# A change to a kernel

A Trainium2 kernel in raw Bass. Each change is traced through the code before it is run; then its result is given, and at the end why.

## The inputs

From the reference program:

~~~python
D_MODEL = 2048
BATCH = 1
SEQ = 128
DEPTH = 1
DEC_BATCH = 1
DEC_SEQ = 512
PAST_LEN = 256
GRID_W = 64
N_HEADS = 16
Q_LORA = 512
KV_LORA = 256
D_NOPE = 128
D_ROPE = 64
D_V = 128
ROPE_FREQS = D_ROPE // 4
ROPE_BASE = 10000.0
Q_BLOCK = 128
GM_WIDTH = 2048
GM_GROUPS = 8
GM_GC = GM_WIDTH // GM_GROUPS
CHUNK = 128
N_EXPERTS = 16
D_FF_EXPERT = D_MODEL // 2
EC_FACTOR = 2
IN_SPLITS = (Q_LORA, KV_LORA, D_ROPE, GM_WIDTH, GM_WIDTH, D_MODEL, D_MODEL)
IN_WIDTH = sum(IN_SPLITS)
EPS = 1e-6
kernel_name = "hybrid_mla_gmlp_ec_diffusion_step"
_drawn_inputs = setup_inputs
def setup_inputs(seed: int = 0) -> dict:
    key = jax.random.key(seed)
    ks = jax.random.split(key, 32)
    f = jnp.float32
    nrm = lambda k, shape, s: jax.random.normal(k, shape, f) * s
    L, D, H = DEPTH, D_MODEL, N_HEADS
    return {
        'x_prompt': nrm(ks[0], (BATCH, SEQ, D), 1.0),
        'x_sample': nrm(ks[1], (DEC_BATCH, DEC_SEQ, D), 1.0),
        'c': nrm(ks[2], (DEC_BATCH, D), 1.0),
        'cache_ckv': nrm(ks[3], (DEC_BATCH, L, PAST_LEN, KV_LORA), 1.0),
        'cache_krope': nrm(ks[4], (DEC_BATCH, L, PAST_LEN, D_ROPE), 1.0),
        'c_ctx': nrm(ks[5], (D,), 1.0),
        'g_attn': 1.0 + nrm(ks[6], (L, D), 0.02),
        'g_ffn': 1.0 + nrm(ks[7], (L, D), 0.02),
        'w_ada': nrm(ks[8], (L, D, 6 * D), 0.5 * D ** -0.5),
        'b_ada': nrm(ks[9], (L, 6 * D), 0.02),
        'w_in': nrm(ks[10], (L, D, IN_WIDTH), D ** -0.5),
        'g_qa': 1.0 + nrm(ks[11], (L, Q_LORA), 0.02),
        'w_qb': nrm(ks[12], (L, Q_LORA, H * (D_NOPE + D_ROPE)), Q_LORA ** -0.5),
        'g_kv': 1.0 + nrm(ks[13], (L, KV_LORA), 0.02),
        'w_uk': nrm(ks[14], (L, KV_LORA, H, D_NOPE), KV_LORA ** -0.5),
        'w_uv': nrm(ks[15], (L, KV_LORA, H, D_V), KV_LORA ** -0.5),
        'w_o_mla': nrm(ks[16], (L, H * D_V, D), (H * D_V) ** -0.5),
        'g_sgu': 1.0 + nrm(ks[17], (L, GM_WIDTH), 0.02),
        'w_s': nrm(ks[18], (L, GM_GROUPS, CHUNK, CHUNK), CHUNK ** -0.5),
        'b_s': 1.0 + nrm(ks[19], (L, GM_GROUPS, CHUNK), 0.02),
        'w_o_gm': nrm(ks[20], (L, GM_WIDTH, D), GM_WIDTH ** -0.5),
        'w_out': nrm(ks[21], (L, D, D), D ** -0.5),
        'w_router': nrm(ks[22], (L, D, N_EXPERTS), D ** -0.5),
        'w_e1': nrm(ks[23], (L, N_EXPERTS, D, D_FF_EXPERT), D ** -0.5),
        'w_e3': nrm(ks[24], (L, N_EXPERTS, D, D_FF_EXPERT), D ** -0.5),
        'w_e2': nrm(ks[25], (L, N_EXPERTS, D_FF_EXPERT, D), D_FF_EXPERT ** -0.5),
        'g_final': 1.0 + nrm(ks[26], (D,), 0.02),
    }
def setup_inputs(seed=0):
    import zlib
    import numpy as np
    out = dict(_drawn_inputs(seed))
    spreads = {}
    factors = {'cache_ckv': 8.0,
     'cache_krope': 8.0,
     'g_attn': 2.893,
     'g_ffn': 8.0,
     'g_qa': 8.0,
     'w_qb': 2.703,
     'g_kv': 2.708,
     'w_uk': 3.105,
     'g_sgu': 8.0,
     'b_s': 8.0,
     'g_final': 2.896}
    for name, (base, spread) in spreads.items():
        noise = np.random.default_rng([zlib.crc32(name.encode()), seed]).standard_normal(out[name].shape)
        drawn = base * np.exp(spread * noise) if base else spread * noise
        out[name] = __import__('jax').numpy.asarray(drawn.astype(out[name].dtype))
    for name, factor in factors.items():
        out[name] = (out[name] * factor).astype(out[name].dtype)
    return out
~~~

## The kernel

This version passes the check below. Parts that the changes do not touch are left out, as marked.

~~~python
from contextlib import ExitStack
import numpy as np
import concourse.bass as bass
from concourse import mybir
ALU = mybir.AluOpType
ACT = mybir.ActivationFunctionType
AX = mybir.AxisListType
F32 = mybir.dt.float32
F32R = mybir.dt.float32r
U32 = mybir.dt.uint32
P = 128
D = 2048
KT = D // P
N_CTX, N_LAT = 128, 512
N_TOK = N_CTX + N_LAT
TT = N_TOK // P
N_PAST = 256
Q_LORA, KV_LORA, D_ROPE = 512, 256, 64
# ... lines 19 to 22 left out
KVR = KV_LORA + D_ROPE
GROUPS, GC = 8, D // 8
EXPERTS, D_FF = 16, D // 2
CAP_LAT, CAP_CTX = 2 * N_LAT // EXPERTS, 2 * N_CTX // EXPERTS
SLOTS = CAP_LAT + CAP_CTX
NC = 512
# ... lines 29 to 40 left out
        self.landed = landed
        self.hi, self.split, self.used = sem(f"{name}_hi"), sem(f"{name}_split"), sem(f"{name}_used")
        self.n_stage, self.n_w = n_stage, n_w
class Map:
    def __init__(self, nc, at):
        self.nc, self.at = nc, at
    def new(self, name, shape, dtype):
        size = 4 * int(np.prod(shape[1:]))
        t = self.nc.alloc_sbuf_tensor_at(name, list(shape), dtype, offset=self.at)
        self.at += (size + 31) // 32 * 32
        assert self.at <= SBUF_TO, (name, self.at)
        return t
def phase_semaphores(ctx, nc, M):
    made = []
    ctx.callback(lambda: M.finished.append(made))
    def sem(name):
        made.append(nc.alloc_semaphore(name))
        return made[-1]
# ... lines 59 to 62 left out
def load_piece(sp, st, n, slot, dst, src):
    sp.wait_ge(st.split, n + 1)
    sp.dma_start(dst, src).then_inc(st.landed[slot], 16)
def piece_hi(act, st, n, slot, uses, dst, src):
    act.wait_ge(st.landed[slot], 16 * uses)
    act.wait_ge(st.used, n + 1)
    act.activation(dst, src, ACT.Copy).then_inc(st.hi, 1)
def piece_lo(dve, st, n, dst, src, hi):
    dve.wait_ge(st.hi, n + 1)
    dve.tensor_tensor(dst, src, hi.bitcast(F32), ALU.subtract).then_inc(st.split, 1)
# ... lines 73 to 76 left out
def pool_wait(pool, sem, value, passed):
    pool.wait_ge(sem, value)
    pool.sem_inc(passed, 1)
def x_tile(I, t):
    return I["x_prompt"][0] if t == 0 else I["x_sample"][0, bass.ts(t - 1, P), :]
def dense_piece(pe, st, n, g, wslot, W, x_hi, x_lo, acc, acc_ready, acc_free, evacuated, width=NC):
# ... lines 83 to 92 left out
    ins.then_inc(st.used, 1)
def wait_acc(engine, st, acc_ready, c, t):
    if t < TT - 1:
        engine.wait_ge(acc_ready, (TT - 1) * c + t + 1)
    else:
        engine.wait_ge(st.used, st.n_w + KG * c + KG)
A1 = 8
def phase_front(nc, M, I, W, O):
    m = Map(nc, M.phase_at)
    hT_at = m.at
    M.hT_hi = m.new("hT_hi", [P, KT, N_TOK], F32R)
    M.hT_lo = m.new("hT_lo", [P, KT, N_TOK], F32R)
    M.hT_end = m.at
    half = 4 * (KT // 2) * N_TOK
    raw = Map(nc, hT_at + half)
    x_row = [raw.new(f"x_row{b}", [P, D], F32) for b in range(2)]
    raw = Map(nc, hT_at + 3 * half)
# ... lines 110 to 115 left out
    M.qk_at = m.at
# ... lines 117 to 132 left out
    M.qaT_hi, M.qaT_lo = (m.new(f"qaT_{h}", [P, KG, N_TOK], F32R) for h in ("hi", "lo"))
    m.at = kr_at
    M.krT_hi, M.krT_lo = (m.new(f"krT_{h}", [P, N_KEY], F32R) for h in ("hi", "lo"))
# ... lines 136 to 141 left out
    m.at = kr_at + 2 * 4 * N_KEY
# ... lines 143 to 157 left out
    M.hw_raw = Map(nc, W.at).new("hw_raw", [P, 2, HW_ALL], F32)
    first = Map(nc, M.phase_at)
    M.ckvT = first.new("ckvT", [P, 2, N_KEY], F32)
    M.ckvT_hi, M.ckvT_lo = (first.new(f"ckvT_{h}", [P, 2, N_KEY], F32R) for h in ("hi", "lo"))
    M.hw_in, M.kv_full, M.kv_in = [M.pool_sem("hw_in0"), M.pool_sem("hw_in1")], M.pool_sem("kv_full_in"), M.pool_sem("kv_in")
# ... lines 163 to 170 left out
    with ExitStack() as ctx:
        sem = phase_semaphores(ctx, nc, M)
        ps = [ctx.enter_context(nc.psum_tensor(f"i_ps{b}", [P, NC], F32)) for b in range(8)]
# ... lines 174 to 182 left out
        x_mod, h_hi, h_lo = sem("x_mod"), sem("h_hi"), sem("h_lo")
# ... lines 184 to 192 left out
        M.front_stored = [(st_sem[t], 16 * n_stores(N_CH)) for t in range(TT)] + [(mod_out, 64 * BLOCKS)]
        q_sq, q_var, q_std, q_inv, q_hat, q_tr, q_hi, q_lo = (sem(f"q_{n}") for n in ("sq", "var", "std", "inv", "hat", "tr", "hi", "lo"))
        k_sq, k_var, k_std, k_inv, k_hat, k_tr, k_hi, k_lo = (sem(f"k_{n}") for n in ("sq", "var", "std", "inv", "hat", "tr", "hi", "lo"))
        rot_part, rot = sem("k_rot_part"), sem("k_rot")
        g_sq, g_sum, g_var, g_std, g_inv, g_hat, g_mm, g_mix, g_tr, g_ev = (
            sem(f"gm_{n}") for n in ("sq", "sum", "var", "std", "inv", "hat", "mm", "mix", "tr", "ev"))
# ... lines 199 to 208 left out
        def _(sp):
            def load_x(t):
                if t >= 3:
                    sp.wait_ge(x_tr, 4 * (t - 2))
                sp.dma_start(x_row[t % 3][:], x_tile(I, t)).then_inc(x_in[t % 3], 16)
            def load_ada(n):
                if n >= 4:
                    sp.wait_ge(a_used, n - 3)
                sp.dma_start(W.stage[:, n % 4, :], I["w_ada1"][n // A1, n % A1]).then_inc(a_in[n % 4], 16)
# ... lines 218 to 223 left out
            def load_ada2(n):
# ... lines 225 to 228 left out
                sp.dma_start(W.stage[:, n % 2, :], I["w_ada2"][n // KT, n % KT]).then_inc(b_landed[n % 2], 16)
# ... lines 230 to 261 left out
        def _(pool):
            pool.memset(M.ident[:], 0.0).then_inc(ident0, 1)
# ... lines 264 to 296 left out
            pool.wait_ge(h_lo, KT)
            pool.dma_start(bias2[:], I["b_ada2"][0]).then_inc(b_in, 16)
            for dst, src in ((g_q[:], I["g_qa"].to_broadcast((P, Q_LORA))), (g_kv[:], I["g_kv"].to_broadcast((P, KV_LORA))),
                             (table[:], I["rope_rows"].rearrange("(t p) n -> p t n", p=P))):
                pool.dma_start(dst, src).then_inc(consts, 16)
# ... lines 302 to 307 left out
            pool.dma_start(O["new_ckv"][0, 0], ev[:, 0, 0:KV_LORA]).then_inc(ctx_out, 16)
# ... lines 309 to 339 left out
            for dst, src in ((M.krT_hi, M.kvT_hi_d[:, 2, :]), (M.krT_lo, M.kvT_lo_d[:, 2, :])):
                pool.dma_start(dst[:], src).then_inc(back_in, 16)
            for dst, src in ((M.qaT_hi, M.qaT_hi_d), (M.qaT_lo, M.qaT_lo_d)):
                for t in range(TT):
                    pool.dma_start(dst[:, :, bass.ts(t, P)], src[t].rearrange("p (j n) -> p j n", j=KG)).then_inc(back_in, 16)
# ... lines 345 to 356 left out
        def _(act):
            def norm(t):
# ... lines 359 to 363 left out
                act.activation(st[:, 2, t:t + 1], st[:, 1, t:t + 1], ACT.Sqrt).then_inc(x_std, 1)
            def turned(t):
                for q in range(2):
                    act.wait_ge(x_tr, 4 * t + q + 1)
                    act.activation(xT[:, 4 * q:4 * q + 4, bass.ts(t, P)], ps[q][:].rearrange("p (j n) -> p j n", j=4),
                                   ACT.Copy).then_inc(ev_act, 1)
            def rows(g):
# ... lines 371 to 373 left out
                act.activation(mod_rows[:], ps[5 + g % 2][:, 0:2 * P], ACT.Copy).then_inc(a_rows, 1)
            def modulated(g):
                for k in range(KG * g, KG * g + KG):
                    act.wait_ge(x_mod, 2 * k + 2)
                    act.activation(M.hT_hi[:, k, :], xT[:, k, :], ACT.Copy).then_inc(h_hi, 1)
            def dense_hi(n):
# ... lines 380 to 382 left out
                act.activation(w_piece(W.hi, n), draw[n % 2][:, 0:KG * WIDTH[n // KG]], ACT.Copy).then_inc(d_hi, 1)
# ... lines 384 to 400 left out
            def q_turned():
                for t in range(TT):
# ... lines 403 to 405 left out
                    act.activation(stg[t % 2][0][:], ps[6 + t % 2][:], ACT.Copy).then_inc(q_hi, 1)
            def k_turned():
                for t in range(KEYT):
# ... lines 409 to 417 left out
                    act.activation(stg[b][0][:, 0:3 * P], ps[6 + b][:, 0:3 * P] if t < TT else past[:, t - TT, :], ACT.Copy).then_inc(k_hi, 1)
            def gm_turned(i):
                for t in range(TT):
# ... lines 421 to 424 left out
                    act.activation(gmT[:, t], ps[6 + n % 2][:].rearrange("p (j n) -> p j n", j=KG), ACT.Copy).then_inc(g_ev, 1)
            def root(var, std, stats):
                act.wait_ge(var, 1)
                act.activation(stats[:, 2, :], stats[:, 1, :], ACT.Sqrt).then_inc(std, 1)
# ... lines 429 to 432 left out
            act.activation(c_st[:, :, 0:2], csil[:].rearrange("p s t -> p t s"), ACT.Copy).then_inc(c_ok, 1)
# ... lines 434 to 462 left out
        def _(dve):
# ... lines 464 to 492 left out
            def modulated(g):
                for k in range(KG * g, KG * g + KG):
                    dve.wait_ge(h_hi, k + 1)
                    dve.tensor_tensor(M.hT_lo[:, k, :], xT[:, k, :], M.hT_hi[:, k, :].bitcast(F32), ALU.subtract).then_inc(h_lo, 1)
# ... lines 497 to 518 left out
            def squares(done, n, src, dst):
                if n:
                    dve.wait_ge(done, n)
                dve.scalar_tensor_tensor(junk[:, 0:src.shape[-1]], src, 1.0, src, ALU.mult, ALU.mult, accum_out=dst).then_inc(done, 1)
            def inverse(std, inv, stats):
                dve.wait_ge(std, 1)
                dve.reciprocal(stats[:, 3, :], stats[:, 2, :]).then_inc(inv, 1)
                dve.wait_ge(inv, 1)
# ... lines 527 to 540 left out
            def k_norm():
# ... lines 542 to 547 left out
                raw = ev[:, :, KV_LORA:KVR]
                dve.tensor_tensor(kr_cos[:], raw, table[:, :, 0:D_ROPE], ALU.mult).then_inc(rot_part, 1)
# ... lines 550 to 632 left out
        def _(pe):
# ... lines 634 to 660 left out
            def dense(c, g, t):
# ... lines 662 to 666 left out
                for j in range(KG):
                    k = KG * g + j
                    if c == 0 and t == 0:
                        pe.wait_ge(h_lo, k + 1)
# ... lines 671 to 676 left out
            def sum_rows(b):
                pe.wait_ge(b_acc, 2 * KT * (b + 1))
# ... lines 679 to 695 left out
            def k_turn(t):
# ... lines 697 to 704 left out
                pe.transpose(ps[6 + t % 2][:, 2 * P:3 * P], kr[:, t, :], M.ident[:]).then_inc(k_tr, 1)
# ... lines 706 to 776 left out
def phase_heads(nc, M, I, W):
    m = Map(nc, W.at + 4 * 2 * HW_ALL)
    raw = M.hw_raw
# ... lines 780 to 789 left out
    M.x_raw_at = M.phase_at + 4 * (2 * KT + KG) * N_TOK
    M.x_raw = Map(nc, M.x_raw_at).new("xT_raw", [P, 2, KG, N_TOK], F32)
    M.proj_w_in, M.proj_x_in = [M.pool_sem(f"proj_w_in{b}") for b in range(4)], [M.pool_sem(f"proj_x_in{b}") for b in range(2)]
# ... lines 793 to 804 left out
    with ExitStack() as ctx:
        sem = phase_semaphores(ctx, nc, M)
        pair = [ctx.enter_context(nc.psum_tensor(f"h_ps{b}", [P, 2, NC], F32)) for b in range(4)]
# ... lines 808 to 814 left out
        M.o_out = o_out
# ... lines 816 to 832 left out
        def cols(u):
            return slice(2 * (u % 2), 2 * (u % 2) + 1)
        @block.sync
        def _(sp):
# ... lines 837 to 842 left out
            for a in range(HEADS):
                if a + 3 < HEADS:
                    next_head(a + 3)
                if a == HEADS - 2:
                    sp.wait_ge(pv, HEADS)
                    for n in range(KG):
                        sp.dma_start(W.stage[:, n, :], I["w_o_gm"][0, n]).then_inc(M.proj_w_in[n], 16)
# ... lines 850 to 857 left out
        def _(act):
            def weights(n):
# ... lines 860 to 864 left out
                act.activation(part_hi[:, b, 0:split_width(n)], raw[:, b, 0:split_width(n)], ACT.Copy).then_inc(w_hi, 1)
            def evac_qn(n):
                act.wait_ge(pq, n + 1)
                act.activation(qn[n % 2][0][:].rearrange("p (c n) -> p c n", c=2), pair[0][:, :, 0:N_TOK // 2], ACT.Copy).then_inc(e_hi, 1)
            def evac_qr(n):
                act.wait_ge(rot_sum, 2 * (n // 2) + 2)
                act.activation(qr[n % 2][own(n), :], rot[n // 2 % 2][own(n), :], ACT.Copy).then_inc(e_hi, 1)
            def evac_kn(n):
                act.wait_ge(pk, n + 1)
                act.activation(kn[n % 2][0][:].rearrange("p (c n) -> p c n", c=2), pair[0][:, :, 0:N_KEY // 2], ACT.Copy).then_inc(e_hi, 1)
            def evac_v(n):
                act.wait_ge(pv, n + 1)
                act.activation(v[n % 2][0][:, 0:4, :], pair[1][:, 0, :].rearrange("p (t d) -> p t d", t=4), ACT.Copy)
                act.activation(v[n % 2][0][:, 4:KEYT, :], pair[1][:, 1, 0:(KEYT - 4) * P].rearrange("p (t d) -> p t d", d=P), ACT.Copy).then_inc(e_hi, 1)
            def exp(a, u):
# ... lines 880 to 882 left out
                act.activation(prob[u % 2][:].rearrange("p (c n) -> p c n", c=2), lat_scores(u), ACT.Exp, bias=red[:, 1, cols(u)],
                               scale=SM_SCALE, accum_out=red[:, 2, cols(u)]).then_inc(exp_ok, 1)
            def turn_hi(a, u):
# ... lines 886 to 893 left out
                act.activation(pT[a % 2][0][:, :, bass.ts(u, P)].rearrange("p (c k) q -> p c k q", c=2),
                               lat_scores(u).rearrange("p c (k q) -> p c k q", q=P), ACT.Copy).then_inc(pt_hi, 1)
            def evac_o(a):
# ... lines 897 to 900 left out
                act.activation(o_sb[a % 2][:, N_CTX:], pair[1][:, 0, :], ACT.Copy).then_inc(o_ev, 1)
# ... lines 902 to 933 left out
        def _(dve):
            lo = lambda out, src, hi: dve.tensor_tensor(out, src, hi.bitcast(F32), ALU.subtract)
            def weights(n):
# ... lines 937 to 939 left out
                lo(part_lo[:, b, w], raw[:, b, w], part_hi[:, b, w]).then_inc(w_lo, 1)
# ... lines 941 to 944 left out
            def rotate(j):
# ... lines 946 to 950 left out
                dst = rot[j // 2 % 2]
                dve.tensor_tensor(dst[:, toks], pair[1][:, j % 2, 0:N_TOK // 2], table[:, 0, toks], ALU.mult).then_inc(rot_part, 1)
# ... lines 953 to 956 left out
                dve.tensor_tensor(dst[:, toks], dst[:, toks], rot_sin[:], ALU.add).then_inc(rot_sum, 1)
# ... lines 958 to 969 left out
            def top(a, u):
# ... lines 971 to 974 left out
                dve.tensor_reduce(red[:, 0, cols(u)], lat_scores(u), AX.XY, ALU.max).then_inc(mx_ok, 1)
# ... lines 976 to 978 left out
            def divide(a, u):
# ... lines 980 to 985 left out
                dve.tensor_scalar(prob[u % 2][:], prob[u % 2][:], red[:, 3, cols(u)], None, ALU.mult).then_inc(p_ok, 1)
# ... lines 987 to 1141 left out
def phase_projects(nc, M, I, W):
# ... lines 1143 to 1156 left out
    M.shift_logit = m.new("shift_logit", [P, 2, EXPERTS], F32)
    M.squares = m.new("x_squares", [P, D // NC, TT], F32)
    M.logitT = m.new("logitT", [EXPERTS, N_TOK], F32)
# ... lines 1160 to 1167 left out
    M.xg = [[wide(first_xg[:, i, t, :]) for t in range(TT)] for i in range(2)]
    M.xg.append([wide(third_xg[:, t, :] if t < 4 else more[:, t, :]) for t in range(TT)])
    M.xg.append([by_j(last_xg, t) for t in range(TT)])
    N_CH = D // NC
    GM, MLA, OUT = range(3)
# ... lines 1173 to 1176 left out
    M.ew_landed = [M.pool_sem(f"ew_landed{n}") for n in range(8)]
    with ExitStack() as ctx:
        new = phase_semaphores(ctx, nc, M)
        sem = lambda n: new(f"proj_{n}")
        ps = [ctx.enter_context(nc.psum_tensor(f"p_ps{b}", [P, NC], F32)) for b in range(8)]
# ... lines 1182 to 1194 left out
        stage = lambda n: W.stage[:, n % 4, :]
# ... lines 1196 to 1208 left out
        def _(sp):
            def load_w(n):
                sp.wait_ge(w_split, n - 3)
                sp.dma_start(stage(n), WT[n // PER][(n % PER) // KG, n % KG]).then_inc(w_in[n % 4], 16)
            def load_x(s, g):
                if x_at(s, g) >= 2:
                    sp.wait_ge(x_l, x_at(s, g) - 1)
                if s == MLA and g == 0:
                    for b in range(2):
                        sp.wait_ge(M.o_out[b], 16 * (HEADS // 2))
                if s == OUT:
                    for b in range(2):
                        sp.wait_ge(turn_out[b], 16 * ((TT * (g + 1) + 1 - b) // 2))
                src = XT[s].rearrange("(g j p) n -> g p j n", g=KG, j=KG)[g]
                sp.dma_start(x_raw[:, g % 2], src).then_inc(x_in[g % 2], 16)
# ... lines 1224 to 1242 left out
            for q in range(4):
                sp.wait_ge(w_split, N_PIECES - 3 + q)
                sp.dma_start(W.stage[:, q, :], I["w_e1"][0, q]).then_inc(M.ew_landed[q], 16)
        @block.gpsimd
        def _(pool):
# ... lines 1248 to 1265 left out
            for c in range(3 * N_CH):
                s, i = c // N_CH, c % N_CH
                for t in range(TT):
# ... lines 1269 to 1274 left out
                    elif s != MLA:
                        dst = M.ma if s == GM else M.xn
                        pool.dma_start(tile(dst, t, i), side[:, t, :]).then_inc(stored[t], 16)
# ... lines 1278 to 1297 left out
        def _(act):
            def weights(n):
# ... lines 1300 to 1304 left out
                act.activation(W.hi[:, n % 2, :], stage(n), ACT.Copy).then_inc(w_h, 1)
            def x_part(s, g):
                act.wait_ge(x_in[g % 2], 16 * (x_at(s, g) // 2 + 1))
                wait_free_group(act, s, g)
                act.activation(x_hi[:, KG * g:KG * g + KG, :], x_raw[:, g % 2], ACT.Copy).then_inc(x_h, 1)
            def back(i):
                for t in range(TT):
# ... lines 1312 to 1315 left out
                    act.activation(turned[:, n % 2], ps[5 + n % 2][:].rearrange("p (j n) -> p j n", j=KG), ACT.Copy).then_inc(tr_ev, 1)
            def last_hi():
                wait_free_group(act, OUT, KG - 1)
                for t in range(TT):
                    n = TT * (N_CH - 1) + t
                    act.wait_ge(tr, n + 1)
                    act.activation(x_hi[:, KT - KG:KT, bass.ts(t, P)], ps[5 + n % 2][:].rearrange("p (j n) -> p j n", j=KG), ACT.Copy).then_inc(x_h, 1)
# ... lines 1323 to 1329 left out
            def xg_turned(i, t):
                n = TT * i + t
                act.wait_ge(xg_tr, n + 1)
                if i < N_CH - 1:
                    if n:
                        act.wait_ge(logit, n)
                    dst, src = wide(xg_T), ps[5]
                else:
                    dst, src = by_j(last_T, t), ps[t]
                act.activation(dst, wide(src[:]), ACT.Copy).then_inc(xg_ev, 1)
            weights(0)
            act.wait_ge(x_in[0], 16)
            for k in range(KG):
                act.activation(x_hi[:, k, :], x_raw[:, 0, k, :], ACT.Copy).then_inc(first_h, 1)
# ... lines 1344 to 1371 left out
        def _(dve):
            sub = lambda out, src, hi: dve.tensor_tensor(out, src, hi.bitcast(F32), ALU.subtract)
            def weights(n):
                dve.wait_ge(w_h, n + 1)
                sub(W.lo[:, n % 2, :], stage(n), W.hi[:, n % 2, :]).then_inc(w_split, 1)
# ... lines 1377 to 1379 left out
            def last_lo():
                for t in range(TT):
                    dve.wait_ge(x_h, 3 * KG - 2 + t + 1)
                    sub(x_lo[:, KT - KG:KT, bass.ts(t, P)], ps[5 + (TT * (N_CH - 1) + t) % 2][:].rearrange("p (j n) -> p j n", j=KG),
                        x_hi[:, KT - KG:KT, bass.ts(t, P)]).then_inc(x_l, 1)
# ... lines 1385 to 1388 left out
            def gained(i, t):
# ... lines 1390 to 1396 left out
                dve.tensor_tensor(M.xg[i][t], wide(side[:, t, :]), wide(gain[:, min(t, 1), :]), ALU.mult).then_inc(xg_ok, 1)
# ... lines 1398 to 1561 left out
def phase_experts(nc, M, I, W, O):
    PB, NP = 8, 24
    N0 = 2 * PB
    LEAD, NS, NW = 3, 8, 3
# ... lines 1566 to 1569 left out
    assert m.at <= M.phase_at + X_END
    m = Map(nc, M.phase_at)
    xg = m.new("xg", [SLOTS, D], F32)
    xT_hi, xT_lo = (m.new(f"xgT_{h}", [P, KT, SLOTS], F32R) for h in ("hi", "lo"))
    sil = m.new("silu_a", [SLOTS, D_FF], F32)
    hid = m.new("hidden", [SLOTS, D_FF], F32)
    HK = D_FF // P
    hT_hi, hT_lo = (m.new(f"hiddenT_{h}", [P, HK, SLOTS], F32R) for h in ("hi", "lo"))
    y = m.new("expert_y", [SLOTS, D], F32)
    assert m.at <= M.phase_at + X_END
    m = Map(nc, M.phase_at + X_END + X_END // 4)
    more_stage = [m.new(f"w_stage{n}", [P, PIECE], F32) for n in range(4, 7)]
    m = Map(nc, M.x_raw_at)
    gate2 = m.new("gate2", [SLOTS, D], F32)
    m = Map(nc, M.phase_at + 2 * X_END)
    more_stage.append(m.new("w_stage7", [P, PIECE], F32))
    m = Map(nc, M.phase_at + 2 * X_END + X_END // 4 * 3)
    gates = m.new("gates", [SLOTS, EXPERTS], F32)
    rows = m.new("rows", [SLOTS, EXPERTS], U32)
    cur_g = m.new("rows_gather", [SLOTS, 1], U32)
    cur_s = m.new("rows_scatter", [SLOTS, 1], U32)
    cur_gate = m.new("gate_now", [SLOTS, 1], F32)
    st = m.new("r_stats", [P, 4, TT], F32)
# ... lines 1593 to 1598 stand in the diff
    idx_f = m.new("r_idx_f", [EXPERTS, SLOTS], F32)
    assert m.at <= M.phase_at + 2 * X_END + X_END // 4 * 3 + 4 * 4 * NC
    rows_lat, rows_ctx = m.new("rows_lat", [CAP_LAT, 1], U32), m.new("rows_ctx", [CAP_CTX, 1], U32)
    fst, rst = m.new("f_stats", [P, 5, TT], F32), m.new("last_stats", [SLOTS, 5], F32)
    assert m.at <= M.phase_at + 2 * X_END + X_END // 4 * 3 + 6144
# ... lines 1604 to 1614 stand in the diff
        s = Stream(sem, "ew", NS, NW, M.ew_landed)
        gathered, scattered = M.pool_sem("gathered"), M.pool_sem("scattered")
        idx_g, idx_s, passed, y_free, gate_in = sem("idx_g"), sem("idx_s"), sem("e_passed"), sem("y_free"), sem("gate2_in")
        x_tr, x_hi, x_lo, sil_ok, hid_ok, h_tr, h_hi, h_lo, y_ev = (
            sem(f"e_{n}") for n in ("x_tr", "x_hi", "x_lo", "sil_ok", "hid_ok", "h_tr", "h_hi", "h_lo", "y_ev"))
        sum2, var, std, inv, scaled = (sem(f"r_{n}") for n in ("sum2", "var", "std", "inv", "scaled"))
        log_tr, log_ok, top, neg, ex, ex_inv, aff_ok, aff_tr, aff_ev, picked, picks, pick_tr, pick_ok = (
            sem(f"r_{n}") for n in ("log_tr", "log_ok", "top", "neg", "ex", "ex_inv", "aff_ok", "aff_tr", "aff_ev", "picked", "picks", "pick_tr", "pick_ok"))
        shift_in, h_ok, h_out = sem("r_shift_in"), sem("r_h_ok"), [M.pool_sem(f"r_h_out{b}") for b in range(3)]
# ... lines 1624 to 1630 stand in the diff
        E2 = I["w_e2"]
        @block.sync
        def _(sp):
            def load(n, slot, src):
                load_piece(sp, s, n, slot, stage(slot), src)
            def first(e, n, j0):
                for which in range(2):
                    for q in range(PB):
                        load(n + PB * which + q, (j0 + PB * which + q) % NS, E13[which][e, q])
            def last(e, n, j0):
                for c in range(2):
                    for q in range(PB // 2):
                        load(n + 4 * c + q, (j0 + 4 * c + q) % NS, E2[e, c, q])
            for r in range(2):
# ... lines 1645 to 1648 left out
            for a, b, r in ((0, CAP_LAT, 1), (CAP_LAT, SLOTS, 0)):
# ... lines 1650 to 1652 left out
            with sp.Fori(0, EXPERTS - 2) as i:
                first(i + 1, NP * i + N0, 0)
                last(i, NP * i + N0 + 2 * PB, 2 * PB)
            n0 = NP * (LAST - 1) + N0
# ... lines 1657 to 1664 left out
        def _(pool):
            pool.sem_inc(y_free, 1)
            pool.sem_inc(x_tr, 3)
            def gather(e):
                pool_wait(pool, x_tr, 3 * e + 3, passed)
                pool.tensor_copy(cur_g[:], rows[:, bass.ds(e, 1)]).then_inc(idx_g, 1)
                pool_wait(pool, idx_g, e + 1, passed)
                pool.indirect_dma_start(out=xg[:], out_offset=None, in_=M.h2,
                                        in_offset=bass.IndirectOffsetOnAxis(ap=cur_g[:, 0:1], axis=0)).then_inc(gathered, 16)
            def scatter(e):
                pool.tensor_copy(cur_s[:], rows[:, bass.ds(e, 1)]).then_inc(idx_s, 1)
                pool.tensor_copy(cur_gate[:], gates[:, bass.ds(e, 1)]).then_inc(idx_s, 1)
                pool_wait(pool, idx_s, 2 * e + 2, passed)
                pool_wait(pool, y_ev, 2 * e + 3, passed)
                pool.indirect_dma_start(out=M.xn, out_offset=bass.IndirectOffsetOnAxis(ap=cur_s[:, 0:1], axis=0),
                                        in_=y[:], in_offset=None, compute_op=ALU.add).then_inc(scattered, 16)
                pool_wait(pool, scattered, 16 * e + 16, y_free)
# ... lines 1682 to 1688 left out
                pool.wait_ge(h_out[b], 32 if b < 2 else 16)
            pool.wait_ge(pick_ok, 2)
            gather(0)
            gather(1)
            with pool.Fori(0, EXPERTS - 2) as i:
                gather(i + 2)
                scatter(i)
            scatter(LAST - 1)
            def load_x(t):
                for h in range(2):
                    pool.dma_start(f_x[t % N_F][h][:], M.xn[bass.ts(t, P), bass.ts(h, D // 2)]).then_inc(f_in[t % N_F], 16)
            pool.tensor_copy(cur_s[:], rows[:, LAST:LAST + 1]).then_inc(idx_s, 1)
            pool.tensor_copy(cur_gate[:], gates[:, LAST:LAST + 1]).then_inc(idx_s, 1)
            pool_wait(pool, idx_s, 2 * LAST + 2, passed)
# ... lines 1703 to 1725 stand in the diff
            return (xT_hi if hi else xT_lo)[:, a:b, :], pair[0][:, g % 2, 0:(b - a) * SLOTS].rearrange("p (k n) -> p k n", n=SLOTS)
        @block.scalar
        def _(act):
            def hi(n, j, i):
                slot = j % NS
                uses = j // NS + 1 if i is None else N0 // NS + NP // NS * i + j // NS + 1
                w = j % NW if i is None else (N0 + j) % NW
                piece_hi(act, s, n, slot, uses, W.hi[:, w, :], stage(slot))
            def rows_hi(e, g):
                act.wait_ge(x_tr, 3 * e + g + 4)
                dst, src = turned_rows(e, g, True)
                act.activation(dst, src, ACT.Copy).then_inc(x_hi, 1)
            def silu(e):
                act.wait_ge(s.used, NW + PB if isinstance(e, int) and e == 0 else NW + N0 + NP * (e - 1) + PB)
                act.activation(sil[:].rearrange("p (c n) -> p c n", c=2), pair[0][0:SLOTS, :, :], ACT.Silu).then_inc(sil_ok, 1)
            def hidden_hi(e):
                act.wait_ge(h_tr, e + 1)
                act.activation(hT_hi[:].rearrange("p (c k) n -> p c k n", c=2), pair[3][:, :, 0:HK // 2 * SLOTS].rearrange("p c (k n) -> p c k n", n=SLOTS),
                               ACT.Copy).then_inc(h_hi, 1)
            def body(i, rows=True):
                n0 = NP * i + N0
                for j in range(NP):
                    hi(n0 + j + LEAD, j + LEAD, i)
# ... lines 1749 to 1763 left out
            act.wait_ge(var, 1)
            act.activation(st[:, 2, :], st[:, 1, :], ACT.Sqrt).then_inc(std, 1)
            act.wait_ge(inv, 1)
# ... lines 1767 to 1786 left out
            def f_squares(t):
                act.wait_ge(f_in[t % N_F], 32 * (t // N_F + 1))
                for h in range(2):
                    if t + h:
                        act.wait_ge(f_sq, 2 * t + h)
                    else:
                        act.wait_ge(sil_ok, EXPERTS)
                    act.activation(pair[0][:], f_x[t % N_F][h][:].rearrange("p (c n) -> p c n", c=2), ACT.Square,
                                   accum_out=fst[:, h, t:t + 1]).then_inc(f_sq, 1)
            def f_root(t):
                act.wait_ge(f_var, t + 1)
                act.activation(fst[:, 3, t:t + 1], fst[:, 2, t:t + 1], ACT.Sqrt).then_inc(f_std, 1)
            def l_square(h):
                act.wait_ge(l_x, h + 1)
                if h:
                    act.wait_ge(l_sq, 1)
                else:
                    act.wait_ge(f_sq, 2 * TT)
                act.activation(pair[0][0:SLOTS], xg[:, bass.ts(h, D // 2)].rearrange("p (c n) -> p c n", c=2), ACT.Square,
# ... lines 1806 to 1827 stand in the diff
            dve.sem_inc(s.split, NS)
            sub = lambda out, src, part: dve.tensor_tensor(out, src, part.bitcast(F32), ALU.subtract)
            def lo(n, j, i):
                slot = j % NS
                w = j % NW if i is None else (N0 + j) % NW
                piece_lo(dve, s, n, W.lo[:, w, :], stage(slot), W.hi[:, w, :])
            def rows_lo(e, g):
                dve.wait_ge(x_hi, 3 * e + g + 1)
                dst, src = turned_rows(e, g, False)
                sub(dst, src, turned_rows(e, g, True)[0]).then_inc(x_lo, 1)
            def hidden(e):
                dve.wait_ge(s.used, NW + N0 if isinstance(e, int) and e == 0 else NW + N0 + NP * (e - 1) + 2 * PB)
                dve.wait_ge(sil_ok, e + 1)
                dve.tensor_tensor(hid[:].rearrange("p (c n) -> p c n", c=2), pair[1][0:SLOTS, :, :],
                                  sil[:].rearrange("p (c n) -> p c n", c=2), ALU.mult).then_inc(hid_ok, 1)
            def hidden_lo(e):
                dve.wait_ge(h_hi, e + 1)
                sub(hT_lo[:].rearrange("p (c k) n -> p c k n", c=2), pair[3][:, :, 0:HK // 2 * SLOTS].rearrange("p c (k n) -> p c k n", n=SLOTS),
                    hT_hi[:].rearrange("p (c k) n -> p c k n", c=2)).then_inc(h_lo, 1)
            def out(e, c, n_end):
                dve.wait_ge(s.used, NW + n_end)
                if c == 0:
                    dve.wait_ge(y_free, e + 1)
                    dve.wait_ge(idx_s, 2 * e + 2)
                half = lambda t: t[:, bass.ts(c, D // 2)].rearrange("p (c n) -> p c n", c=2)
                dve.scalar_tensor_tensor(half(y), pair[2 + c][0:SLOTS, :, :], cur_gate[:], half(gate2), ALU.mult, ALU.mult).then_inc(y_ev, 1)
            def body(i, rows=True):
                n0 = NP * i + N0
# ... lines 1856 to 1875 left out
            dve.tensor_scalar(st[:, 1, :], st[:, 0, :], 1.0 / D, EPS, ALU.mult, ALU.add).then_inc(var, 1)
            dve.wait_ge(std, 1)
            dve.reciprocal(st[:, 3, :], st[:, 2, :]).then_inc(inv, 1)
            dve.wait_ge(inv, 1)
# ... lines 1880 to 1909 left out
            dve.tensor_scalar(idx_f[:, 0:CAP_LAT], idx_f[:, 0:CAP_LAT], float(N_CTX), None, ALU.add).then_inc(picks, 1)
            dve.wait_ge(pick_tr, 1)
            dve.tensor_copy(rows[:], pair[3][0:SLOTS, 0, EXPERTS:2 * EXPERTS]).then_inc(pick_ok, 1)
            dve.tensor_copy(gates[:], pair[3][0:SLOTS, 0, 0:EXPERTS]).then_inc(pick_ok, 1)
            dve.tensor_scalar(rows_lat[:], pair[3][0:CAP_LAT, 0, 2 * EXPERTS - 1:2 * EXPERTS], -float(N_CTX), None, ALU.add).then_inc(rows_y_ok, 1)
            dve.tensor_copy(rows_ctx[:], pair[3][0:CAP_CTX, 0, 3 * EXPERTS - 1:3 * EXPERTS]).then_inc(rows_y_ok, 1)
# ... lines 1916 to 1927 left out
            def f_variance(t):
                dve.wait_ge(f_sq, 2 * t + 2)
                dve.tensor_tensor(fst[:, 2, t:t + 1], fst[:, 0, t:t + 1], fst[:, 1, t:t + 1], ALU.add).then_inc(f_sum, 1)
                dve.wait_ge(f_sum, t + 1)
                dve.tensor_scalar(fst[:, 2, t:t + 1], fst[:, 2, t:t + 1], 1.0 / D, EPS, ALU.mult, ALU.add).then_inc(f_var, 1)
            def f_normal(t):
                dve.wait_ge(f_std, t + 1)
                dve.reciprocal(fst[:, 4, t:t + 1], fst[:, 3, t:t + 1]).then_inc(f_inv, 1)
                dve.wait_ge(f_inv, t + 1)
                dve.wait_ge(g_in, 16)
                for h in range(2):
                    x = f_x[t % N_F][h][:]
                    dve.scalar_tensor_tensor(x, x, fst[:, 4, t:t + 1], g_final[:, bass.ts(h, D // 2)], ALU.mult, ALU.mult).then_inc(f_ok, 1)
            def l_add(h):
                dve.wait_ge(gathered, 16 * EXPERTS + 16)
                dve.wait_ge(y_ev, 2 * LAST + 2 + h)
                c = bass.ts(h, D // 2)
                dve.tensor_tensor(xg[:, c], xg[:, c], y[:, c], ALU.add).then_inc(l_x, 1)
            def last_hidden():
                dve.wait_ge(s.used, NW + n0 + 3 * PB)
                dve.wait_ge(sil_ok, EXPERTS)
                dve.tensor_tensor(hid[:].rearrange("p (c n) -> p c n", c=2), pair[1][0:SLOTS, :, :],
# ... lines 1950 to 1956 stand in the diff
                if j == 11:
# ... lines 1958 to 1976 stand in the diff
            dve.tensor_scalar(rst[:, 2:3], rst[:, 2:3], 1.0 / D, EPS, ALU.mult, ALU.add).then_inc(l_var, 1)
            dve.wait_ge(l_std, 1)
            dve.reciprocal(rst[:, 4:5], rst[:, 3:4]).then_inc(l_inv, 1)
            dve.wait_ge(l_inv, 1)
            for h in range(2):
                c = bass.ts(h, D // 2)
                dve.scalar_tensor_tensor(xg[:, c], xg[:, c], rst[:, 4:5], g_final[0:SLOTS, c], ALU.mult, ALU.mult).then_inc(l_ok, 1)
        @block.tensor
        def _(pe):
            pe.sem_inc(s.used, NW)
            pe.sem_inc(y_ev, 1)
            def turn_rows(e, g):
                if g == 0:
# ... lines 1990 to 1995 left out
                for k in range(a, b):
                    ins = pe.transpose(pair[0][:, g % 2, bass.ts(k - a, SLOTS)], xg[:, bass.ts(k, P)], M.ident[0:SLOTS, 0:SLOTS])
                ins.then_inc(x_tr, 1)
            def up(n, q, w, out):
                pe.wait_ge(s.split, n + 1 + NS)
                for j in range(2):
                    k = 2 * q + j
                    for c in range(2):
                        cols = slice(j * D_FF + c * NC, j * D_FF + (c + 1) * NC)
                        ins = product(pe, out[0:SLOTS, c, :], xT_hi[:, k, :], xT_lo[:, k, :], W.hi[:, w, cols], W.lo[:, w, cols], k == 0, k == KT - 1)
                ins.then_inc(s.used, 1)
            def turn_hidden(e):
                pe.wait_ge(hid_ok, e + 1)
                pe.wait_ge(y_ev, 2 * e + 1)
                for k in range(HK):
                    ins = pe.transpose(pair[3][:, k // (HK // 2), bass.ts(k % (HK // 2), SLOTS)], hid[:, bass.ts(k, P)], M.ident[0:SLOTS, 0:SLOTS])
                ins.then_inc(h_tr, 1)
            def down(e, n, c, q, w):
                if q == 0 and c == 0:
                    pe.wait_ge(h_lo, e + 1)
                pe.wait_ge(s.split, n + 1 + NS)
                for j in range(2):
                    k = 2 * q + j
# ... lines 2019 to 2024 stand in the diff
                pe.wait_ge(x_lo, 3 * i + 6)
                pe.wait_ge(sil_ok, i + 1)
                for q in range(PB):
                    up(n0 + q, q, (N0 + q) % NW, pair[0])
                turn_hidden(i)
                for q in range(PB):
                    up(n0 + PB + q, q, (N0 + PB + q) % NW, pair[1])
                for c in range(2):
                    for q in range(PB // 2):
                        j = 2 * PB + 4 * c + q
                        down(i, n0 + j, c, q, (N0 + j) % NW)
                        if j == 16 and rows:
                            turn_rows(i + 2, 0)
# ... lines 2038 to 2040 left out
            for t in range(TT):
                ins = pe.transpose(pair[1][:, 0, bass.ts(t, EXPERTS)], M.logitT[:, bass.ts(t, P)], M.ident[0:EXPERTS, 0:EXPERTS])
            ins.then_inc(log_tr, 1)
            for t in range(TT):
                pe.wait_ge(aff_ok, t + 1)
                out = pair[2][0:EXPERTS, 0, bass.ts(t - 1, P)] if t else pair[2][0:EXPERTS, 1, 0:P]
                pe.transpose(out, aff[:, t, :], M.ident[:]).then_inc(aff_tr, 1)
# ... lines 2048 to 2050 left out
            pe.transpose(pair[3][0:CAP_CTX, 0, 2 * EXPERTS:3 * EXPERTS], idx_f[:, CAP_LAT:SLOTS], M.ident[0:EXPERTS, 0:EXPERTS]).then_inc(pick_tr, 1)
# ... lines 2052 to 2054 left out
            for q in range(PB):
                up(q, q, q % NW, pair[0])
            for q in range(PB):
                up(PB + q, q, (PB + q) % NW, pair[1])
# ... lines 2059 to 2062 left out
            n0 = NP * (LAST - 1) + N0
            pe.wait_ge(x_lo, 3 * LAST + 3)
            pe.wait_ge(sil_ok, LAST)
            for q in range(PB):
                up(n0 + q, q, (N0 + q) % NW, pair[0])
                if q == 4:
                    turn_hidden(LAST - 1)
            for c in range(2):
                for q in range(PB // 2):
                    j = PB + 4 * c + q
                    down(LAST - 1, n0 + j, c, q, (N0 + j) % NW)
            for q in range(PB):
                j = 2 * PB + q
                up(n0 + j, q, (N0 + j) % NW, pair[1])
            turn_hidden(LAST)
# ... lines 2078 to 2084 stand in the diff
    inv = inv.astype(np.float32)
    return np.stack([(t // 64).astype(np.float32)[:, None] * inv, (t % 64).astype(np.float32)[:, None] * inv], 1)
def constants():
    a = rope_angles()
    cos = np.ones((N_TOK, 2, 2, ROPE_FREQS), np.float32)
    sin = np.zeros((N_TOK, 2, 2, ROPE_FREQS), np.float32)
    cos[N_CTX:] = np.cos(a)[:, :, None, :]
    sin[N_CTX:] = np.stack([-np.sin(a), np.sin(a)], 2)
    cos, sin = (t.transpose(0, 2, 1, 3).reshape(N_TOK, D_ROPE) for t in (cos, sin))
    turned = np.roll(sin.reshape(N_TOK, 2, D_ROPE // 2), 1, 1).reshape(N_TOK, D_ROPE)
    return {"rope_rows": np.concatenate([cos, sin], 1),
            "rope_cols": np.concatenate([cos, cos, turned, turned], 1).reshape(N_TOK, 2, P).transpose(2, 1, 0).reshape(P, 2 * N_TOK)}
def halves_first(a):
    return a.reshape(*a.shape[:-1], 2, 2, ROPE_FREQS).swapaxes(-2, -3).reshape(a.shape)
def build(nc, I, O, phases=99):
    outer = ExitStack()
    M, W = Names(), Names()
    M.finished = []
    M.pool_sem = lambda name: outer.enter_context(nc.semaphore(name))
    keep = Map(nc, SBUF_FROM)
    M.ident = keep.new("ident", [P, P], F32)
    M.c_st = keep.new("c_st", [P, KT, 32], F32)
    W.at = keep.at
    W.stage = keep.new("w_stage", [P, 4, PIECE], F32)
# ... lines 2109 to 2112 left out
    M.phase_at = keep.at
    dram = lambda name, shape: nc.dram_tensor(name, shape, F32, kind="Internal").ap()
    M.mod = dram("mod", [2, 6 * D])
    M.acts = dram("acts", [N_TOK, 4 * D])
    M.oaT = dram("oaT", [D, N_TOK])
    M.ma = dram("ma", [N_TOK, D])
    M.mT = dram("mT", [D, N_TOK])
    M.xn = dram("xn", [N_TOK, D])
    M.h2 = dram("h2", [N_TOK, D])
    M.obT = dram("obT", [D, N_TOK])
    rounded = lambda name, shape: nc.dram_tensor(name, shape, F32R, kind="Internal").ap()
    M.qaT_hi_d, M.qaT_lo_d = (rounded(f"qaT_{h}_d", [TT, P, KG * P]) for h in ("hi", "lo"))
    M.kvT_hi_d, M.kvT_lo_d = (rounded(f"kvT_{h}_d", [P, 3, N_KEY]) for h in ("hi", "lo"))
    M.ckvT_d = dram("ckvT_d", [P, 2, N_TOK])
# ... lines 2127 to 2145 left out
def front_inputs(c, c_ctx, g_attn, w_ada, b_ada):
# ... lines 2147 to 2153 left out
    cols = np.concatenate([cs, by_tile(b[0:D]), by_tile(b[D:2 * D]), by_tile(g)], 1)
# ... lines 2155 to 2170 left out
def kernel(**inputs):
# ... lines 2172 to 2174 left out
    arrays, I, O = {}, {}, {}
# ... lines 2176 to 2184 left out
    for name, a in {**rest, **constants(), **front_inputs(**front), **mix_inputs(**mix), **head_weights(**own)}.items():
        a = np.ascontiguousarray(laid_out(name, np.asarray(a)))
        arrays[f"in_{name}"] = a
        I[name] = nc.dram_tensor(f"in_{name}", a.shape, mybir.dt.from_np(a.dtype), kind="ExternalInput").ap()
    for name, shape in _OUTS.items():
        O[name] = nc.dram_tensor(f"out_{name}", shape, F32, kind="ExternalOutput").ap()
# ... lines 2191 to 2193 left out
~~~

## The check

Each version is built for the chip and then run in the instruction-level simulator with its race detector on. The run must end, and the outputs must be finite and agree with the reference within bounds. A version can fail by a data race, a semaphore race, a deadlock, NaN or inf, wrong values, a read of memory that it has not written, or a refusal by the build. The simulator fills memory that was never written with NaN and refuses most reads of bytes that still belong to an earlier tile.

## Change 1, to the kernel above

~~~diff
--- before.py
+++ after.py
@@ -1593,6 +1593,8 @@
     sm = m.new("r_softmax", [P, 4, TT], F32)
     logits = m.new("r_logits", [P, TT, EXPERTS], F32)
     aff = m.new("r_aff", [P, TT, EXPERTS], F32)
+    PLAIN = 3
+    hT_raw = Map(nc, m.at).new("hiddenT_raw", [P, HK, SLOTS], F32)
     affT = m.new("r_affT", [EXPERTS, N_TOK], F32)
     val = m.new("r_val", [EXPERTS, SLOTS], F32)
     idx = m.new("r_idx", [EXPERTS, SLOTS], U32)
@@ -1604,11 +1606,12 @@
     g_final = Map(nc, M.phase_at + 2 * X_END + X_END // 4 * 3 + 6144).new("g_final_rows", [P, D], F32)
     f_x = [[Map(nc, M.phase_at + at).new(f"f_x{b}{h}", [P, D // 2], F32) for h, at in enumerate(ats)] for b, ats in enumerate((
         (X_END, X_END + 2 * D), (2 * X_END + X_END // 4 + 4 * D, 2 * X_END + X_END // 4 + 6 * D), (2 * X_END + X_END // 4 + 8 * D, X_END + X_END // 4 + 3 * 4 * PIECE)))]
+    f_x.append([Map(nc, M.phase_at + 4 * D + h * 4 * KT * SLOTS).new(f"f_x3{h}", [P, D // 2], F32) for h in range(2)])
+    f_x.append([Map(nc, M.phase_at + 4 * D + 2 * 4 * KT * SLOTS + h * 4 * D_FF).new(f"f_x4{h}", [P, D // 2], F32) for h in range(2)])
     N_F = len(f_x)
     LAST = EXPERTS - 1
     stage = lambda slot: W.stage[:, slot, :] if slot < 4 else more_stage[slot - 4][:]
     TXG = ((0, 6), (6, 12), (12, 16))
-    F_AT = (23, 24, 25, 28, 30)
     with ExitStack() as ctx:
         sem = phase_semaphores(ctx, nc, M)
         pair = [ctx.enter_context(nc.psum_tensor(f"e_ps{b}", [P, 2, NC], F32)) for b in range(4)]
@@ -1624,7 +1627,7 @@
         f_in, f_out, g_in = [M.pool_sem(f"f_in{b}") for b in range(N_F)], [M.pool_sem(f"f_out{b}") for b in range(N_F)], sem("f_g_in")
         f_sq, f_sum, f_var, f_std, f_inv, f_ok, rows_y_ok, last_out = (
             *(sem(f"f_{n}") for n in ("sq", "sum", "var", "std", "inv", "ok", "rows")), M.pool_sem("last_out"))
-        l_x, l_sq, l_sum, l_var, l_std, l_inv, l_ok = (sem(f"last_{n}") for n in ("x", "sq", "sum", "var", "std", "inv", "ok"))
+        l_x, l_sq, l_sum, l_var, l_std, l_inv, l_ok, l_warm, l_raw = (sem(f"last_{n}") for n in ("x", "sq", "sum", "var", "std", "inv", "ok", "warm", "raw"))
         clear_finished(nc, M)
         block = ctx.enter_context(nc.Block())
         E13 = [I[n] for n in ("w_e1", "w_e3")]
@@ -1703,23 +1706,26 @@
             pool_wait(pool, x_tr, 3 * LAST + 6, passed)
             pool.indirect_dma_start(out=xg[:], out_offset=None, in_=M.xn,
                                     in_offset=bass.IndirectOffsetOnAxis(ap=cur_s[:, 0:1], axis=0)).then_inc(gathered, 16)
-            for t in range(N_F):
+            for t in range(TT):
+                if t == 3:
+                    pool_wait(pool, s.used, NW + NP * (LAST - 1) + N0 + 3 * PB, passed)
+                if t == 4:
+                    pool_wait(pool, h_tr, LAST + 1, passed)
                 load_x(t)
             for t in range(TT):
                 pool.wait_ge(f_ok, 2 * t + 2)
                 dst = O["y_prompt"][0] if t == 0 else O["y_sample"][0, bass.ts(t - 1, P), :]
                 for h in range(2):
-                    pool.dma_start(dst[:, bass.ts(h, D // 2)], f_x[t % N_F][h][:]).then_inc(f_out[t % N_F], 16)
-                if t + N_F < TT:
-                    pool.wait_ge(f_out[t % N_F], 32)
-                    load_x(t + N_F)
-            for b in range(N_F):
-                pool.wait_ge(f_out[b], 32 * len(range(b, TT, N_F)))
+                    pool.dma_start(dst[:, bass.ts(h, D // 2)], f_x[t][h][:]).then_inc(f_out[t], 16)
             pool.wait_ge(rows_y_ok, 2)
             pool.wait_ge(l_ok, 2)
-            for a, b, which, y_all in ((0, CAP_LAT, rows_lat, O["y_sample"][0]), (CAP_LAT, SLOTS, rows_ctx, O["y_prompt"][0])):
-                pool.indirect_dma_start(out=y_all, out_offset=bass.IndirectOffsetOnAxis(ap=which[:, 0:1], axis=0),
-                                        in_=xg[a:b, :], in_offset=None).then_inc(last_out, 16)
+            pool.wait_ge(f_out[0], 32)
+            pool.indirect_dma_start(out=O["y_prompt"][0], out_offset=bass.IndirectOffsetOnAxis(ap=rows_ctx[:, 0:1], axis=0),
+                                    in_=xg[CAP_LAT:SLOTS, :], in_offset=None).then_inc(last_out, 16)
+            for t in range(1, TT):
+                pool.wait_ge(f_out[t], 32)
+            pool.indirect_dma_start(out=O["y_sample"][0], out_offset=bass.IndirectOffsetOnAxis(ap=rows_lat[:, 0:1], axis=0),
+                                    in_=xg[0:CAP_LAT, :], in_offset=None).then_inc(last_out, 16)
             pool.wait_ge(last_out, 32)
         def turned_rows(e, g, hi):
             a, b = TXG[g]
@@ -1806,22 +1812,28 @@
                                accum_out=rst[:, h:h + 1]).then_inc(l_sq, 1)
             n0 = NP * (LAST - 1) + N0
             for j in range(4 * PB):
-                if j + LEAD < 4 * PB:
+                if j + LEAD < 4 * PB - PLAIN:
                     hi(n0 + j + LEAD, j + LEAD, LAST - 1)
                 if j == 5:
                     hidden_hi(LAST - 1)
                 if j == 7:
                     silu(LAST)
+                if j == 8:
+                    act.activation(rst[:, 3:4], M.ident[0:SLOTS, 0:1], ACT.Sqrt).then_inc(l_warm, 1)
                 if j == 23:
                     hidden_hi(LAST)
-                for t, at in enumerate(F_AT):
-                    if j == at:
-                        f_squares(t)
-                    if j == at + 1:
-                        f_root(t)
+                    act.wait_ge(h_lo, LAST + 1)
+                    act.activation(hT_raw[:].rearrange("p (c k) n -> p c k n", c=2), pair[3][:, :, 0:HK // 2 * SLOTS].rearrange("p c (k n) -> p c k n", n=SLOTS),
+                                   ACT.Copy).then_inc(l_raw, 1)
+            f_squares(0)
+            for t in range(TT):
+                f_root(t)
+                if t + 1 < TT:
+                    f_squares(t + 1)
             l_square(0)
             l_square(1)
             act.wait_ge(l_var, 1)
+            act.wait_ge(l_warm, 1)
             act.activation(rst[:, 3:4], rst[:, 2:3], ACT.Sqrt).then_inc(l_std, 1)
         @block.vector
         def _(dve):
@@ -1950,7 +1962,9 @@
                                   sil[:].rearrange("p (c n) -> p c n", c=2), ALU.mult).then_inc(hid_ok, 1)
             n0 = NP * (LAST - 1) + N0
             for j in range(4 * PB):
-                if j + LEAD < 4 * PB:
+                if j == 22:
+                    last_hidden()
+                if j + LEAD < 4 * PB - PLAIN:
                     lo(n0 + j + LEAD, j + LEAD, LAST - 1)
                 if j == 5:
                     hidden_lo(LAST - 1)
@@ -1958,19 +1972,21 @@
                     out(LAST - 1, 0, n0 + PB + 4)
                 if j == 15:
                     out(LAST - 1, 1, n0 + 2 * PB)
-                if j == 23:
-                    last_hidden()
+                if j == 22:
                     hidden_lo(LAST)
-                if j == 27:
-                    out(LAST, 0, n0 + 3 * PB + 4)
-                    l_add(0)
-                for t, at in enumerate(F_AT):
-                    if j == at:
-                        f_variance(t)
-                    if j == at + 1:
-                        f_normal(t)
+            f_variance(0)
+            out(LAST, 0, n0 + 3 * PB + 4)
+            l_add(0)
+            f_normal(0)
+            f_variance(1)
+            f_normal(1)
+            f_variance(2)
             out(LAST, 1, n0 + 4 * PB)
             l_add(1)
+            for t in range(2, TT):
+                f_normal(t)
+                if t + 1 < TT:
+                    f_variance(t + 1)
             dve.wait_ge(l_sq, 2)
             dve.tensor_tensor(rst[:, 2:3], rst[:, 0:1], rst[:, 1:2], ALU.add).then_inc(l_sum, 1)
             dve.wait_ge(l_sum, 1)
@@ -2019,6 +2035,14 @@
                     for cc in range(2):
                         cols = slice(j * D // 2 + cc * NC, j * D // 2 + (cc + 1) * NC)
                         ins = product(pe, pair[2 + c][0:SLOTS, cc, :], hT_hi[:, k, :], hT_lo[:, k, :], W.hi[:, w, cols], W.lo[:, w, cols], k == 0, k == HK - 1)
+                ins.then_inc(s.used, 1)
+            def down_plain(c, q, j):
+                pe.wait_ge(s.landed[j % NS], 16 * (N0 // NS + NP // NS * (LAST - 1) + j // NS + 1))
+                for jj in range(2):
+                    k = 2 * q + jj
+                    for cc in range(2):
+                        cols = slice(jj * D // 2 + cc * NC, jj * D // 2 + (cc + 1) * NC)
+                        ins = pe.matmul(pair[2 + c][0:SLOTS, cc, :], hT_raw[:, k, :], stage(j % NS)[:, cols], start=(k == 0), stop=(k == HK - 1))
                 ins.then_inc(s.used, 1)
             def body(i, rows=True):
                 n0 = NP * i + N0
@@ -2078,7 +2102,12 @@
             for c in range(2):
                 for q in range(PB // 2):
                     j = 3 * PB + 4 * c + q
-                    down(LAST, n0 + j, c, q, (N0 + j) % NW)
+                    if c == 1 and q == 0:
+                        pe.wait_ge(l_raw, 1)
+                    if j < 4 * PB - PLAIN:
+                        down(LAST, n0 + j, c, q, (N0 + j) % NW)
+                    else:
+                        down_plain(c, q, j)
 def rope_angles():
     t = np.arange(N_LAT)
     inv = 1.0 / (10000.0 ** (np.arange(ROPE_FREQS, dtype=np.float32) / ROPE_FREQS))
~~~

### Trace

1. The hunks in order.
- H1: `PLAIN = 3`; new `hT_raw` [128, 8, 80] F32, placed at `m.at` through a fresh `Map`, so `m.at` does not advance.
- H2: `f_x[3]` and `f_x[4]` added, `N_F` goes from 3 to 5, `F_AT` removed.
- H3: semaphores `l_warm` and `l_raw`.
- H4 (pool): five `load_x` up front, with waits on `s.used` (t=3) and `h_tr` (t=4); reload block removed; `f_out[t]` waits split around the two scatters.
- H5 (ACT): `hi` stops three pieces early; warm Sqrt into `rst[:, 3:4]` at j=8; copy of `pair[3]` into `hT_raw` at j=23; `f_squares`/`f_root` moved after the loop.
- H6, H7 (DVE): `last_hidden` and `hidden_lo(LAST)` at j=22; `lo` stops three early; tail reordered.
- H8, H9 (PE): `down_plain`; `pe.wait_ge(l_raw, 1)`; j=29..31 use plain fp32 matmuls.

2. Constants: SLOTS = 64+16 = 80, HK = 8, LAST = 15, n0 = 24·14+16 = 352, last piece n = 383. `s.used` = 3 + pieces finished; `s.split` = 8 + `lo` calls.

3. H1, aliasing. `hT_raw` takes 8·80·4 = 2560 bytes. `affT` [16, 640] takes 2560 bytes at the same offset, and `val` follows, so the overlap is exactly `affT`. Does a live access of `affT` meet the copy? `affT` serves routing, which ends in `pick_ok`; gathers wait `pick_ok >= 2`, and the copy waits `h_lo >= 16`, far downstream of them. The write under the name `hT_raw` covers [128, 2, 4, 80], the whole tensor, before PE's `l_raw` wait. The DVE lines using `affT` are left out.

4. H2, offsets from `phase_at`. `xg` 0..8192, `xT_hi` 8192..13312, `xT_lo` 13312..18432, `sil` 18432..22528, `hid` 22528..26624. `f_x[3][h]` sits at 8192 + 5120h, 4096 bytes each: inside `xT_hi` and `xT_lo`. `f_x[4][h]` sits at 18432 + 4096h: exactly `sil` and `hid`. No new space is taken. Four more `M.pool_sem` plus two phase semaphores are allocated; the total cannot be formed from the printed lines.

5. H4, t=3. Is `xT` dead? The wait is `s.used >= 3+336+16+24 = 379`, meaning pieces 0..375 are finished. The last `up` is n0+2·8+7 = 375, with `then_inc(s.used)` on its last matmul. The Trainium skill, "TensorE: Matmul & The Clock Gate", states matmuls complete in program order, so every reader of `xT` is done; its ACT and DVE writers precede through `x_lo >= 48`.

6. H4, t=4. `h_tr >= 16` is `turn_hidden(LAST)`, the last reader of `hid`; it waited `hid_ok >= 16`, raised by `last_hidden`, the last reader of `sil`. Both buffers are free at that wait. Does the pool stall anyone? `s.used` 379 needs `out(14, ·)` only via `y_free >= 15` and `idx_s >= 30`, raised by `scatter(13)` and `scatter(14)` earlier in the pool stream. `turn_hidden(LAST)` needs `y_ev >= 31`, given by DVE at j=15. No cycle.

7. H4, removed block. Its `f_out` waits guarded buffer reuse, and each tile now owns a buffer. `f_squares` waits `f_in[t] >= 32·(t//5+1) = 32`: both halves. The `y_prompt` scatter follows `f_out[0] >= 32`, the `y_sample` scatter follows `f_out[1..4] >= 32`, so each overwrite comes after its plain store. `last_out >= 32` is the full count of two DMAs.

8. H6/H7, deadlock from moving `last_hidden` to j=22? It waits `s.used >= 379`, needing piece 375 = n0+23. PE's `up` waits `split >= 384`, which is `lo(375)` at j=20. That precedes j=22. `hidden_lo(15)` waits `h_hi >= 16`, given by ACT at j=23. Before it ACT runs `hi` at j=22 (n=377, `used >= 378`) and j=23 (n=378, `used >= 379`), both met after piece 375. PE then runs `turn_hidden(LAST)` (`hid_ok` 16 from DVE j=22), ACT `hidden_hi`, DVE `hidden_lo`. At j=22 DVE runs `lo(377)` between the two, needing `hi >= 378` from ACT j=22, available. The chain resolves.

9. H5, copy into `hT_raw`. PSUM readers of `pair[3]` between `turn_hidden(LAST)` and the next writer: `hidden_hi` (same engine), `hidden_lo` (closed by `act.wait_ge(h_lo, LAST + 1)`). Next writer is `down(LAST, c=1, q=0)` at j=28, behind `pe.wait_ge(l_raw, 1)`; `down` with c=0 writes `pair[2]` only. ACT's later `hi` at j=24, 25 (n=379, 380) need `used >= 380, 381`, pieces 376, 377, which depend on `h_lo` and `lo(377)` only. The bank has one engine at a time.

10. H8/H9, `down_plain`. j=29, 30, 31 use slots 5, 6, 7; uses = 2 + 3·14 + 3 + 1 = 48, wait 768, the formula of `hi` with i=14. Do the loads still issue? `load_piece(n)` waits `split >= n+1`; for 383 that is 384, while the final `split` is 8+381 = 389. Group: j=28 covers k=0,1 with `k == 0` as start; the plain ones cover k=2..7 with start false, stop at k=7, in banks `pair[3][:, cc]`. No other start touches those banks between. Operands are both F32 SBUF, [128, 80] and [128, 512], output fp32 PSUM in one bank; matmul loads fp32 weights itself. `product` is left out. Values: `hT_raw` is the unsplit hidden transpose, `stage` the unsplit weight. `used` reaches 3+384 = 387, which `out(LAST, 1, 384)` awaits.

11. H5, warm Sqrt. It reads `M.ident[0:80, 0:1]`, values 1 and 0, finite results. Second write of `rst[:, 3:4]` follows `act.wait_ge(l_warm, 1)`; DVE reads it after `l_std`. The neighbours write other columns.

12. Tail order, run by hand. ACT: sq0, root0, sq1, root1, … root4, `l_square`. DVE: var0, `out(15,0)`, `l_add(0)`, norm0, var1, norm1, var2, `out(15,1)`, `l_add(1)`, norm2, var3, norm3, var4, norm4. All `hi` (to 380) and `lo` (to 380) precede the tails, so PE finishes unaided. var t needs `f_sq >= 2t+2`, root t needs var t, sq t+1 follows root t: no cycle. `out(15,0)` needs `y_free >= 16` (`scatter(14)`) and `idx_s >= 32`, both before the pool's loads. Pool stores wait `f_ok` after all loads.

13. `pair[0]` as scratch for the squares. The first waits `sil_ok >= 16`, later ones chain on `f_sq`; `l_square(0)` waits `f_sq >= 10`. PE's last `pair[0]` write precedes `silu(15)`. `out(15,0)` overwriting `y` follows `scatter(14)` completion through `y_free`. `load_x` reads `M.xn` after that same completion.

14. Weighing. No certain fault appears: waits match counts, every aliased buffer is released before its new writer. The residual risks are build limits (semaphore count, a mixed fp32r/fp32 group) that the printed lines do not decide. The riskiest new access is the DMA into `f_x[3]` over `xT_hi`/`xT_lo`, closed by `pool_wait(pool, s.used, NW + NP * (LAST - 1) + N0 + 3 * PB, passed)`; next is the write to `pair[3]` at j=28, closed by `pe.wait_ge(l_raw, 1)`. The version is expected to pass.

Verdict before the run: it passes the check (chance of passing: 77 in 100).

### Result

The version passed the check. It also gave the right result on a Trainium2 chip.

## Why change 1 passed

A near version failed with a data race:

~~~text
PsumBankConflict: PSUM bank conflict (core 0): DVE READ(e_ps3) and the earlier Activation READ(e_ps3) both use PSUM bank 6, partitions 0-31, and nothing orders them: the earlier instruction is Activation instruction #1141 and engine DVE is only synchronized with Activation instructions through #1140.
Prior Instruction I-17599 : ACT Activation out=[dt.float32@hiddenT_raw_16788_set:[[640, 128], [1, 640]]] in=[dt.float32@e_ps3_set:[[1024, 128], [512, 2], [1, 320]], 0, 1, 0] func=ActivationFunctionType.Copy  update:S[last_raw]++1
[cut]
~~~

From that version to this one:

~~~diff
--- before.py
+++ after.py
@@ -1823,4 +1823,5 @@
                 if j == 23:
                     hidden_hi(LAST)
+                    act.wait_ge(h_lo, LAST + 1)
                     act.activation(hT_raw[:].rearrange("p (c k) n -> p c k n", c=2), pair[3][:, :, 0:HK // 2 * SLOTS].rearrange("p c (k n) -> p c k n", n=SLOTS),
                                    ACT.Copy).then_inc(l_raw, 1)
@@ -2037,5 +2038,4 @@
                 ins.then_inc(s.used, 1)
             def down_plain(c, q, j):
-                pe.wait_ge(l_raw, 1)
                 pe.wait_ge(s.landed[j % NS], 16 * (N0 // NS + NP // NS * (LAST - 1) + j // NS + 1))
                 for jj in range(2):
@@ -2103,4 +2103,6 @@
                 for q in range(PB // 2):
                     j = 3 * PB + 4 * c + q
+                    if c == 1 and q == 0:
+                        pe.wait_ge(l_raw, 1)
                     if j < 4 * PB - PLAIN:
                         down(LAST, n0 + j, c, q, (N0 + j) % NW)
~~~

The weakest spot is the new ACT copy of `pair[3]` into `hT_raw`. It reads the same banks that DVE's `hidden_lo(LAST)` reads, and without the added wait both are released by `hidden_hi(LAST)`: DVE through `h_hi >= 16`, ACT as the next instruction on its queue. The deciding rule is in the Trainium skill, "PSUM — Partial Sum Buffer": two different engines on one bank × quadrant collide, read against read included, and colliding readers mostly get wrong data.

`act.wait_ge(h_lo, LAST + 1)` holds the copy until `hidden_lo(15)` has raised `h_lo` to 16. The near version lacked that line. Its message names a DVE read and an ACT read of `e_ps3`, bank 6, unordered. The ACT side is I-17599, which writes `hiddenT_raw` and raises `last_raw`. DVE was synchronized through #1140, which is `hidden_hi(LAST)`, the instruction before the copy that raises `h_hi` to 16, and not #1141. The DVE side is `hidden_lo(LAST)`: the only later DVE reader of `e_ps3`, `out(LAST, 1, ·)`, waits for pieces that PE runs behind `l_raw`. Message and skill agree.

In the earlier kernel `h_hi` alone ordered the two readers; the copy is a third.

The second guard is `pe.wait_ge(l_raw, 1)` at `c == 1 and q == 0`. Inside `down_plain` it first acts at j=29, while `down` at j=28 already writes `pair[3]`. That write was still ordered after the copy in the near version: `down` at j=28 (n=380) waits `s.split >= 389`, which needs `lo(380)`, which waits for ACT's `hi(380)`, queued at j=25 behind the copy. Moving the wait makes that order direct; it is not what removes the reported fault. The passing version gave the right result on a chip.

The trace in hindsight. The forecast was right, by the right cause. Step 9 decided it: it named `act.wait_ge(h_lo, LAST + 1)` against `hidden_lo` and `pe.wait_ge(l_raw, 1)` before j=28, though step 14 ranked the `f_x[3]` DMA as riskier and omitted the `h_lo` wait.

Step 9 says that pieces 376 and 377 "depend on `h_lo` and `lo(377)` only". This is loose rather than wrong: piece 376 waits for `lo(376)` at j=21, which precedes `lo(377)` on the DVE queue, and the `hi` calls for n=379, 380 also wait `st.landed[slot]`.

Steps 3 (DVE use of `affT`), 4 (semaphore total) and 10 (`product`) rested on left-out lines. The build and the chip run settle the semaphore count and the group that mixes `product` with plain fp32 matmuls.

To carry over. When a raw Bass change adds a reader of a PSUM bank × quadrant, list every other engine that reads or writes that bank × quadrant and find a semaphore wait or a barrier that orders each pair, read against read included. Place the writer's wait before the first matmul into the bank, not before the first one that uses the copied data.
